# A change to a kernel

A Trainium2 kernel in Tile. Each change is traced through the code before it is run; then its result is given, and at the end why.

## The inputs

From the reference program:

~~~python
D_MODEL = 1024
BATCH = 1
SEQ = 1024
DEPTH = 1
DEC_BATCH = 8
DEC_SEQ = 8
PAST_LEN = 8192
PAGE_SIZE = 128
SSD_EXPAND = 2
SSD_WIDTH = SSD_EXPAND * D_MODEL
SSD_HEAD_DIM = 64
SSD_HEADS = SSD_WIDTH // SSD_HEAD_DIM
SSD_GROUPS = 8
SSD_HEADS_PER_GROUP = SSD_HEADS // SSD_GROUPS
SSD_STATE = 128
SSD_CONV = 4
SSD_CHUNK = 128
SSD_CONV_DIM = SSD_WIDTH + 2 * SSD_GROUPS * SSD_STATE
S5_WIDTH = D_MODEL
S5_GROUP_SIZE = 16
S5_GROUPS = S5_WIDTH // S5_GROUP_SIZE
S5_STATE = 64
DT_MIN = 0.001
DT_MAX = 0.1
NORM_EPS = 1e-6
PROJ_SIZES = (SSD_WIDTH, SSD_CONV_DIM, SSD_HEADS, S5_WIDTH, S5_WIDTH, D_MODEL, D_MODEL)
PROJ_DIM = sum(PROJ_SIZES)
kernel_name = 'hybrid_ssd_s5_gated_decode_step'
_first_inputs = setup_inputs
_narrow_inputs = setup_inputs
~~~

The reference program's inputs, by name, type and shape:

~~~text
x_prompt: float32 [1, 1024, 1024]
x_sample: float32 [8, 8, 1024]
state_conv: float32 [1, 8, 3, 4096]
state_ssm: float32 [1, 8, 32, 64, 128]
state_s5_re: float32 [1, 8, 64, 64]
state_s5_im: float32 [1, 8, 64, 64]
norm_w: float32 [1, 1024]
w_in: float32 [1, 1024, 10272]
conv_w: float32 [1, 4, 4096]
conv_b: float32 [1, 4096]
dt_bias: float32 [1, 32]
A_log: float32 [1, 32]
D_ssd: float32 [1, 32]
ssd_norm_w: float32 [1, 2048]
w_down_ssd: float32 [1, 2048, 1024]
lam_re: float32 [1, 64, 64]
lam_im: float32 [1, 64, 64]
log_dt: float32 [1, 64]
B_re: float32 [1, 64, 64, 16]
B_im: float32 [1, 64, 64, 16]
C_re: float32 [1, 64, 16, 64]
C_im: float32 [1, 64, 16, 64]
D_s5: float32 [1, 1024]
w_glu: float32 [1, 1024, 1024]
b_glu: float32 [1, 1024]
w_down_s5: float32 [1, 1024, 1024]
w_out: float32 [1, 1024, 1024]
final_norm_w: float32 [1024]
~~~

## The kernel

This version passes the check below. Parts that the changes do not touch are left out, as marked.

~~~python
import math
from contextlib import ExitStack
from itertools import chain
import numpy as np
import concourse.bacc as bacc
import concourse.bass as bass
import concourse.tile as tile
from concourse import mybir
from concourse.bass_utils import run_bass_kernel_spmd
F32 = mybir.dt.float32
F32R = mybir.dt.float32r
I32 = mybir.dt.int32
AF = mybir.ActivationFunctionType
ALU = mybir.AluOpType
MUL, ADD, SUB, MAX, MIN = ALU.mult, ALU.add, ALU.subtract, ALU.max, ALU.min
P = 128
TOK = 1088
BLOCKS = ((0, 512), (512, 288), (800, 288))
HALF, QTR = 544, 272
RAW, SQ = 4, 5
RATE_S5 = 1.57
BEFORE = (0, 0, 0, 0, 0, 0, 1, 1, 1, 1, 1, 1, 1, 1, 1, 1, 1, 1)
BESIDE = (2, 1, 1, 1, 2, 1, 1, 2, 1, 1, 3, 1, 2, 1, 1, 0, 2, 1)
AFTER = (2, 1, 2, 2, 1, 2, 2, 1, 2, 2, 1, 2, 3, 0, 0)
WARM = 8
EPS = 1e-6
NOSYNC = mybir.DependencyInfo(mybir.DependencyClass.NoSync, mybir.DependencyReason.DATA)
NEG = -1e30
STORES = {2: ((0, 2), (2, 4), (4, 6), (6, 8)), 5: ((0, 1), (5, 6), (1, 3), (6, 7), (3, 5), (7, 8))}
W_GLU, W_DS5, W_DSSD, W_OUT = 80, 88, 96, 112
C_ID, C_TRI, C_NEG, C_STRI, C_SNEG, C_SBLK, C_EYE, C_ONE, C_R4, C_S3, C_S4 = 0, 128, 256, 384, 448, 512, 576, 592, 720, 724, 728
NCONST = 760
K_NW, K_CW, K_CB, K_SNW, K_BG, K_DS, K_D5, K_DTB, K_AL, K_FW = 0, 8, 136, 168, 184, 192, 208, 216, 248, 280
NPACK = 288
class Ordered:
    def __init__(self, tc, engine):
        self.tc, self.engine, self.last, self.filler = tc, engine, None, None
        self.every, self.count = 1, 0
    def __getattr__(self, name):
        f = getattr(self.engine, name)
        def call(*args, **kw):
            ins = f(*args, **kw).ins
            if self.last is not None:
                self.tc.add_manual_dep(ins, self.last.name, NOSYNC, reason="order")
            self.last = ins
            self.count += 1
            if self.filler and self.count % self.every == 0:
                filler, self.filler = self.filler, None
                next(filler, None)
                self.filler = filler
        return call
class Kernel:
    def __init__(self, ctx, tc, a):
        self.ctx, self.tc, self.a, self.nc = ctx, tc, a, tc.nc
        self.n = 0
        self.pe = Ordered(tc, tc.nc.tensor)
        self.sync0 = Ordered(tc, tc.nc.sync)
        self.side = []
        self.credit = 0.0
        self.sums = self.s0 = None
    def pool(self, name, side=None, **kw):
        p = self.tc.tile_pool(name=name, bufs=1, side=side, reuse_waits="tile", **kw)
        return p
    def name(self, s):
        self.n += 1
        return f"{s}_{self.n}"
    def t(self, pool, shape, tag, bufs=1, dt=F32):
        return pool.tile(shape, dt, tag=tag, bufs=bufs, name=self.name(tag))
    def mm(self, *args, **kw):
        self.pe.matmul(*args, **kw)
    def tr(self, *args):
        self.pe.transpose(*args)
    def psum(self, tag):
        bufs = {"d": 3, "t": 2, "y": 2, "s": 1}[tag]
        return self.pp.tile([P, 512], F32, tag=tag, bufs=bufs, name=self.name("ps" + tag))
# ... lines 76 to 78 left out
        V.tensor_scalar(y.bitcast(I32), v.bitcast(I32), 1, None, op0=ALU.logical_shift_right)
# ... lines 80 to 84 left out
        for _ in range(3):
# ... lines 86 to 91 left out
    def rsqrt(self, pool, v, shape, tag, V=None):
        for y in self.rsqrt_steps(pool, v, shape, tag, V or self.nc.vector):
            pass
        return y
    def weights(self, idx, sync=None, S=None, V=None, cut=0):
        nc = self.nc
        raw = self.t(self.wp, [P, 8, P], "raw", 2)
        hi = self.t(self.wp, [P, 8, P], "whi", 2, F32R)
        lo = self.t(self.wp, [P, 8, P], "wlo", 2, F32R)
        (sync or nc.sync).dma_start(raw, self.a["wt"][idx])
        if S is None:
            for part in (slice(0, cut), slice(cut, 8)) if cut else (slice(0, 8),):
                self.split([x[:, part] for x in (hi, lo, raw)], nc.scalar, nc.vector)
        return hi, lo, raw
    @staticmethod
    def split(w, S, V):
        hi, lo, raw = w
        S.copy(hi, raw)
        V.tensor_tensor(lo, raw, hi.bitcast(F32), op=SUB)
    def dense(self, idx, xh, xl, evac, blocks=BLOCKS, w=None, mid=None):
        wh, wl, _ = w or self.weights(idx)
        n = 8
        for bi, (b0, nb) in enumerate(blocks):
            ps = self.psum("d")
            for k in range(n):
                if mid and k == 4:
                    mid()
                for j, (l, m) in enumerate(((wh, xh), (wl, xh), (wh, xl))):
                    self.mm(ps[:, :nb], l[:, k], m[k][:, b0:b0 + nb],
                            start=k == 0 and j == 0, stop=k == n - 1 and j == 2)
            evac(bi, b0, nb, ps[:, :nb])
            yield nb * len(blocks) / TOK if len(blocks) > 1 else 1
    def drive(self, main, rate=0.0):
        for part in main:
            self.credit += next(rate, 1) if hasattr(rate, "__next__") else rate * (part or 1)
            while self.credit >= 1:
                self.credit -= 1
                self.stage()
    def stage(self):
        while self.side:
            try:
                next(self.side[0])
                return True
            except StopIteration:
                self.side.pop(0)
        return False
    def flush(self):
        while self.stage():
            pass
        self.credit = 0.0
    def cmul_steps(self, E, tmp, shape, ore, oim, ar, ai, br, bi, tag="cm"):
        for o, x, y, op in ((ore, br, bi, SUB), (oim, bi, br, ADD)):
            t1 = self.t(tmp, shape, tag + "1")
            t2 = self.t(tmp, shape, tag + "2")
            E.tensor_tensor(t1, ar, x, op=MUL)
            yield
            E.tensor_tensor(t2, ai, y, op=MUL)
            yield
            E.tensor_tensor(o, t1, t2, op=op)
            yield
    def cmul(self, *args, **kw):
        for _ in self.cmul_steps(*args, **kw):
            pass
    def setup(self):
# ... lines 156 to 158 left out
        self.sg = ctx.enter_context(self.pool("stage", side="left"))
        self.pp = ctx.enter_context(self.pool("psum", space=bass.MemoryType.PSUM))
        self.dp = ctx.enter_context(self.tc.tile_pool(name="dram", bufs=1, space=bass.MemoryType.DRAM))
        self.cn = self.t(self.cp, [P, NCONST], "cn")
# ... lines 163 to 169 left out
        for nm, sh in (("cs", [32, TOK]), ("yz", [16, P, TOK]), ("ssq", [8, TOK]), ("rs", [8, TOK]),
                       ("dt", [P, TOK]), ("sz5", [8, P, TOK]), ("ta", [8, P, TOK]), ("tb", [8, P, TOK]), ("mb", [8, P, TOK])):
            self.d[nm] = [self.dp.tile(sh[1:], F32, tag=f"{nm}{i}", name=f"d_{nm}{i}") for i in range(sh[0])] \
                if len(sh) == 3 else self.dp.tile(sh, F32, tag=nm, name=f"d_{nm}")
    def zt(self):
        return self.t(self.sg, [P, 512], "zt", 3)
    def norm_in(self, tiles, dst, V, params):
        nc, a, pk = self.nc, self.a, self.pk
        S, G = Ordered(self.tc, nc.scalar), Ordered(self.tc, nc.gpsimd)
        sync = self.sync0
        self.hh = [self.t(self.hp, [P, TOK], f"hh{k}", dt=F32R) for k in range(8)]
        self.hl = [self.t(self.hp, [P, TOK], f"hl{k}", dt=F32R) for k in range(8)]
        ws, bank, raw = {}, {}, {}
        W = HALF // 4
        nw = lambda k: pk[:, K_NW + k:K_NW + k + 1]
        sl = lambda h: slice(HALF * h, HALF * h + HALF)
        part = lambda h, b: slice(HALF * h + QTR * b, HALF * h + QTR * b + QTR)
        def weight(j, cuts=(0, 8)):
            ws[j] = [self.t(self.wp, [P, 8, P], tag, 2, dt) for tag, dt in (("whi", F32R), ("wlo", F32R), ("raw", F32))]
            for k in zip(cuts, cuts[1:]):
                sync.dma_start(ws[j][2][:, slice(*k)], a["wt"][tiles[j]][:, slice(*k)])
                yield
        def weight_split(j, k0, k1):
            wh, wl, wr = (x[:, k0:k1] for x in ws[j])
            S.copy(wh, wr)
            V.tensor_tensor(wl, wr, wh.bitcast(F32), op=SUB)
        def product(j, h, k):
            wh, wl, _ = ws[j]
            for b in range(2):
                if k == 0:
                    bank[j, h, b] = self.psum("tdyddtyd"[4 * h + 2 * (j % 2) + b])
                for i, (l, m) in enumerate(((wh, self.hh), (wl, self.hh), (wh, self.hl))):
                    self.mm(bank[j, h, b][:, :QTR], l[:, k], m[k][:, part(h, b)], start=k + i == 0, stop=k == 7 and i == 2)
        def pair(j, h, lag):
            for k in range(8 + lag):
                if k < 8:
                    product(j, h, k)
                if k >= lag:
                    product(j + 1, h, k - lag)
                for jj, kk in ((j, k), (j + 1, k - lag)):
                    if kk == 7:
                        for b in range(2):
                            ps = bank[jj, h, b][:, :QTR]
                            if jj < RAW:
                                raw[jj, h, b] = self.t(p0, [P, QTR], "z", 12)
                                S.copy(raw[jj, h, b], ps)
                            else:
                                self.silu_evac(dst[jj], HALF * h + QTR * b, ps)
                yield
        def some(g, n):
            for _ in range(n):
                next(g, None)
        with ExitStack() as st:
            p0 = st.enter_context(self.pool("p0", side="left"))
            wu = self.t(p0, [P, P], "wu")
            G.memset(wu, 0.0)
            on = self.t(p0, [P, 32], "on")
            S.activation(on, wu[:, :32], AF.Copy, bias=1.0)
            acc = [self.psum("s"), None]
            for _ in range(WARM):
                self.mm(acc[0][:, :P], wu, wu, start=True, stop=True)
            xr, sq, half = {}, {}, {}
            rsb = self.t(p0, [P, TOK], "rsb")
            total = [self.t(p0, [P, HALF], "total", 2) for _ in range(2)]
            def load(h, k):
                xr[h, k] = self.t(p0, [P, HALF], "x", 16)
                sync.dma_start(xr[h, k], a["xt"][:, k, sl(h)])
            def split_hi(k, h):
                S.activation(self.hh[k][:, sl(h)], xr[h, k], AF.Copy, scale=nw(k))
            def split_lo(k, h):
                V.scalar_tensor_tensor(self.hl[k][:, sl(h)], xr[h, k], nw(k), self.hh[k][:, sl(h)].bitcast(F32), op0=MUL, op1=SUB)
            def square(k, h, E, into=None):
                t = sq[h, k] = self.t(p0, [P, HALF], "sq", SQ) if k or into is None else into
                if E is S:
                    S.activation(t, xr[h, k], AF.Square)
                else:
                    E.tensor_tensor(t, xr[h, k], xr[h, k], op=MUL)
                if k and into is not None:
                    G.tensor_tensor(into, into, t, op=ADD)
            def add(h, t, first, last):
                if first:
                    acc[h] = acc[h] or self.psum("s")
                for j in range(4):
                    self.mm(acc[h][32 * j:32 * j + 32, :W], on, t[:, W * j:W * j + W], start=first, stop=last)
            def norms(h):
                v = self.t(p0, [P, W], "v")
                V.tensor_scalar(v, acc[h][:, :W], 1.0 / 1024, EPS, op0=MUL, op1=ADD)
                rs = self.rsqrt(p0, v, [P, W], "r", V)
                half[h] = self.t(p0, [P, 4, W], "sq", SQ)
                V.tensor_tensor(half[h], rs.unsqueeze(1).to_broadcast([P, 4, W]),
                                self.cn[:, C_R4:C_R4 + 4].unsqueeze(2).to_broadcast([P, 4, W]), op=MUL)
            def spread(h, b):
                ps = self.psum("s")
                self.mm(ps[:, :QTR], self.ones, half[h][:, 2 * b:2 * b + 2].rearrange("p j w -> p (j w)"), start=True, stop=True)
                S.copy(rsb[:, part(h, b)], ps[:, :QTR])
            def steps(h, b, tag):
                ps = self.psum(tag)[:, :QTR]
                for k in range(8):
                    j = k % 4
                    self.mm(ps[32 * j:32 * j + 32], wd[:, k], xr[h, k][:, QTR * b:QTR * b + QTR], start=k < 4, stop=k > 3)
                o = self.zt()[:, :QTR]
                V.tensor_tensor(o, ps, rsb[:, part(h, b)], op=MUL)
                sync.dma_start(self.d["dt"][:, part(h, b)], o)
            def gates(h, js):
                todo = []
                for j in js:
                    for b in range(2):
                        z, th = raw[j, h, b], self.zt()[:, :QTR]
                        G.tensor_tensor(z, z, rsb[:, part(h, b)], op=MUL)
                        S.activation(th, z, AF.Tanh, scale=0.5)
                        todo.append((z, th, dst[j][:, part(h, b)]))
                        if len(todo) > 1:
                            gate(*todo.pop(0))
                        yield
                gate(*todo.pop())
            def gate(z, th, out):
                V.scalar_tensor_tensor(z, th, 1.0, z, op0=ADD, op1=MUL)
                sync.dma_start(out, z)
            def finish(h):
                def scale(k):
                    (G if h and k in (1, 3, 5, 6, 7) else V).tensor_tensor(xr[h, k], xr[h, k], rsb[:, sl(h)], op=MUL)
                scale(0)
                scale(1)
                for k in range(8):
                    if k < 6:
                        scale(k + 2)
                    split_hi(k, h)
                    split_lo(k, h)
                    yield
            w0 = weight(0, (0, 2, 8))
            sync.dma_start(pk[:, :8], a["pk"][:, :8])
            load(0, 0)
            next(w0)
            load(0, 1)
            next(w0)
            for k in range(2, 8):
                if k == 3:
                    some(weight(1), 1)
                load(0, k)
            sync.dma_start(self.cn, a["cn"])
            sync.dma_start(pk[:, 8:], a["pk"][:, 8:])
            for k in range(8):
                load(1, k)
            wd = self.t(p0, [P, 8, 32], "wd")
            sync.dma_start(wd, a["wdt"])
            split_hi(0, 0)
            weight_split(0, 0, 2)
            split_lo(0, 0)
            split_hi(1, 0)
            split_lo(1, 0)
            weight_split(0, 2, 8)
            for k in range(2, 8):
                if k == 4:
                    S.copy(ws[1][0], ws[1][2])
                split_hi(k, 0)
                split_lo(k, 0)
                if k == 4:
                    V.tensor_tensor(ws[1][1], ws[1][2], ws[1][0].bitcast(F32), op=SUB)
            for k in range(8):
                square(k, 0, S if k in (3, 5, 7) else G, total[0])
            for k in range(8):
                split_hi(k, 1)
                split_lo(k, 1)
            for k in range(4):
                square(k, 1, G, total[1])
            G.tensor_tensor(wd, wd, pk[:, K_NW:K_NW + 8].unsqueeze(2).to_broadcast([P, 8, 32]), op=MUL)
            A = pair(0, 0, 4)
            some(A, 18)
            some(weight(2), 1)
            some(weight(3), 1)
            A = pair(0, 1, 2)
            for k in range(10):
                some(A, 1)
                if k == 2:
                    add(0, total[0], True, True)
                    next(params)
                    V.filler = params
                    norms(0)
                if k in (7, 8):
                    spread(0, k - 7)
                if k == 7:
                    for kk in range(4, 8):
                        square(kk, 1, S if kk % 2 else G)
                    weight_split(2, 0, 2)
                    weight_split(2, 2, 8)
            some(A, 9)
            weight_split(3, 0, 2)
            weight_split(3, 2, 8)
            steps(0, 0, "d")
            A = pair(2, 0, 4)
            gt = gates(0, (0, 1))
            for k in range(12):
                some(A, 1)
                if k == 1:
                    add(1, total[1], True, False)
                    for kk in range(4, 8):
                        add(1, sq[1, kk], False, kk == 7)
                    norms(1)
                some(gt, 1)
                if k in (7, 8):
                    spread(1, k - 7)
                if k == 10:
                    steps(0, 1, "d")
            some(A, 9)
            V.every = 8
            fA = finish(0)
            gt = chain(gates(1, (0, 1)), gates(0, (2, 3)), gates(1, (2, 3)))
            A = pair(2, 1, 4)
            some(weight(4), 1)
            some(weight(5), 1)
            for k in range(12):
                some(A, 1)
                if k in (3, 8):
                    steps(1, k == 8, "s")
                if k == 7:
                    weight_split(4, 0, 2)
                    weight_split(4, 2, 8)
                some(fA, 1)
                some(gt, k < 5)
            some(A, 9)
            weight_split(5, 0, 2)
            weight_split(5, 2, 8)
            V.every = 1
            for _ in finish(1):
                pass
            V.every = 99
            some(gt, 99)
        V.filler = None
        yield
        for h in range(2):
            yield from pair(4, h, 4)
    def decays(self, p):
        nc, pk, cn = self.nc, self.pk, self.cn
        V, S = nc.vector, nc.scalar
        W = 288
        keep = lambda nm, w=W: self.t(p, [P, w], nm)
        self.dt, self.ncs, self.dec = keep("dt"), keep("ncs"), keep("dec")
        self.etot, self.etots = keep("etot", 256), keep("etots", 256)
        dts = self.t(p, [P, 1115], "xc", 8)
        b1, b2 = (self.t(p, [P, TOK], "ysb", 2) for _ in range(2))
        nc.sync.dma_start(dts[:, :TOK], self.d["dt"])
        yield
        ps = self.psum("t")
        for c in range(9):
            n = P if c < 8 else 64
            self.mm(ps[:n, c * 32:(c + 1) * 32], dts[:, c * P:c * P + n], self.cn[:, C_S4:C_S4 + 32], start=True, stop=True)
        dt = self.dt
        bc = lambda c0: pk[:, c0:c0 + 32].unsqueeze(1).to_broadcast([P, 9, 32])
        v3 = lambda x: x.rearrange("p (c h) -> p c h", h=32)
        v, e, s = (b1[:, W * j:W * j + W] for j in range(3))
        s2, q, da = (b2[:, W * j:W * j + W] for j in range(3))
        nc.gpsimd.memset(v[64:, 256:], 0.0)
        V.tensor_tensor(v3(v)[:, :8], v3(ps[:, :W])[:, :8], bc(K_DTB)[:, :8], op=ADD)
        V.tensor_tensor(v[:64, 256:], ps[:64, 256:W], pk[:64, K_DTB:K_DTB + 32], op=ADD)
        V.scalar_tensor_tensor(e, v, -1.0, v, op0=MUL, op1=MAX)
        S.activation(e, e, AF.Exp, scale=-1.0)
        V.tensor_scalar(s, e, 2.0, None, op0=ADD)
        V.reciprocal(s, s)
        V.tensor_tensor(s, s, e, op=MUL)
        V.tensor_tensor(s2, s, s, op=MUL)
        V.tensor_scalar(q, s2, 1.0 / 17, None, op0=MUL)
        for k in (15, 13, 11, 9, 7, 5, 3):
            V.scalar_tensor_tensor(q, q, 1.0 / k, s2, op0=ADD, op1=MUL)
        V.scalar_tensor_tensor(q, q, 1.0, s, op0=ADD, op1=MUL)
        V.tensor_scalar(v, v, 0.0, None, op0=MAX)
        V.scalar_tensor_tensor(dt, q, 2.0, v, op0=MUL, op1=ADD)
        ea = self.t(p, [P, 256], "xdt", 2)[:, :32]
        S.activation(ea, pk[:, K_AL:K_AL + 32], AF.Exp)
# ... lines 438 to 441 left out
        for _ in range(7):
            yield
        row = self.t(p, [32, 1115], "xc", 8)[:, :TOK]
        for c0 in (0, 4):
            ps = self.psum("y")
            for c in range(4):
                cc = c0 + c
                self.mm(ps[:32, c * P:(c + 1) * P], da[:, cc * 32:(cc + 1) * 32], self.tri, start=True, stop=True)
            V.tensor_copy(row[:, c0 * P:c0 * P + 512], ps[:32])
        ps = self.psum("s")
        self.mm(ps[:32, :64], da[:64, 256:], cn[:64, C_STRI:C_STRI + 64], start=True, stop=True)
        V.tensor_copy(row[:, 1024:], ps[:32, :64])
        nc.sync.dma_start(self.d["cs"], row)
        ps = self.psum("t")
        for b in range(2):
            for j in range(4):
                self.mm(ps[32 * j:32 * j + 32, 32 * b:32 * b + 32], cn[:64, C_STRI + 32 * b:C_STRI + 32 * b + 32], da[:64, 256:],
                        start=True, stop=True)
        self.esm = pk[:, K_DTB:K_DTB + 64].rearrange("p (b h) -> p b h", h=32)
        S.activation(pk[:, K_DTB:K_DTB + 64], ps[:, :64], AF.Exp)
        yield
        cs = self.psum("t")
        self.mm(cs[:, :256], self.tri, da[:, :256], start=True, stop=True)
        V.tensor_scalar(self.ncs[:, :256], cs[:, :256], -1.0, None, op0=MUL)
        css = self.psum("t")
        self.mm(css[:64, :32], cn[:64, C_STRI:C_STRI + 64], da[:64, 256:], start=True, stop=True)
        V.tensor_scalar(self.ncs[:64, 256:], css[:64, :32], -1.0, None, op0=MUL)
        tot = self.psum("y")
        self.mm(tot[:, :256], self.ones, da[:, :256], start=True, stop=True)
        S.activation(self.etot, tot[:, :256], AF.Exp)
        V.tensor_tensor(self.dec[:, :256], tot[:, :256], self.ncs[:, :256], op=ADD)
        tots = self.psum("y")
        self.mm(tots[:64, :32], cn[:64, C_SBLK:C_SBLK + 64], da[:64, 256:], start=True, stop=True)
        V.tensor_tensor(self.dec[:64, 256:], tots[:64, :32], self.ncs[:64, 256:], op=ADD)
        S.activation(self.dec[:, :256], self.dec[:, :256], AF.Exp)
        S.activation(self.dec[:64, 256:], self.dec[:64, 256:], AF.Exp)
        ts = self.psum("s")
        self.mm(ts[:, :256], self.ones[:64], dab.rearrange("p b h -> p (b h)"), start=True, stop=True)
        S.activation(self.etots, ts[:, :256], AF.Exp)
        yield
    def conv_tile(self, p, idx, mt, out):
        nc = self.nc
        V, S, G = nc.vector, nc.scalar, nc.gpsimd
# ... lines 485 to 488 left out
        def evac(bi, b0, nb, ps):
            if bi < 2:
                S.copy(xp[:, 3 + b0:3 + b0 + nb], ps)
            else:
                S.copy(xp[:, 3 + b0:1027], ps[:, :224])
                S.copy(sv[:, :, 3:11], ps[:, 224:].rearrange("p (b t) -> p b t", t=8))
                G.tensor_copy(self.cso[:, mt, 0], xp[:, 1024:1027])
                G.tensor_copy(self.cso[:, mt, 1:9], sv[:, :, 8:11])
                xc = self.t(p, [P, 1115], "xc", 8)
                cw = lambda j: self.cwh[:, mt * 4 + j:mt * 4 + j + 1]
                W = 1112
# ... lines 500 to 506 left out
    def gate_tile(self, p, idx, out):
        nc = self.nc
        sz = self.t(p, [P, TOK], "sz", 3)
        out.append(sz)
        def evac(bi, b0, nb, ps):
            th = self.zt()
            nc.scalar.activation(th[:, :nb], ps, AF.Tanh, scale=0.5)
            nc.vector.scalar_tensor_tensor(sz[:, b0:b0 + nb], th[:, :nb], 1.0, ps, op0=ADD, op1=MUL)
        yield from self.dense(idx, self.hh, self.hl, evac)
    def silu_evac(self, dst, b0, ps, sync=None):
        nc, nb = self.nc, ps.shape[1]
        th = self.zt()
        nc.scalar.activation(th[:, :nb], ps, AF.Tanh, scale=0.5)
        nc.vector.scalar_tensor_tensor(th[:, :nb], th[:, :nb], 1.0, ps, op0=ADD, op1=MUL)
        (sync or nc.sync).dma_start(dst[:, b0:b0 + nb], th[:, :nb])
    def silu_out(self, idx, dst, cut=0):
        w = self.weights(idx, cut=cut)
        yield from self.dense(idx, self.hh, self.hl, lambda bi, b0, nb, ps: self.silu_evac(dst, b0, ps), w=w)
    def tanh_out(self, idx, dst):
        nc = self.nc
        def evac(bi, b0, nb, ps):
            th = self.zt()
            nc.scalar.activation(th[:, :nb], ps, AF.Tanh, scale=0.5)
            nc.sync.dma_start(dst[:, b0:b0 + nb], th[:, :nb])
        yield from self.dense(idx, self.hh, self.hl, evac)
    def ssd(self, p, g, xcs, szs):
        nc, a = self.nc, self.a
        V, S, G = nc.vector, nc.scalar, nc.gpsimd
        x0, x1, Bc, Cc = xcs
        def load(g):
            s0 = self.t(p, [P, 8, 256], "s0")
            nc.sync.dma_start(s0, a["s0"][g])
            return s0
        ys = [self.t(p, [P, TOK], "ysb", 2) for _ in range(2)]
        h4 = lambda x: x.rearrange("p (h q) -> p h q", h=4)
        s0 = self.s0 or load(g)
        state = [None]
        chunk = {}
        def prepare(c):
            smp = c == 8
            L = 64 if smp else P
# ... lines 548 to 551 left out
            if smp:
                xs = []
                for src in (x0, x1, Bc, Cc):
# ... lines 555 to 557 left out
                    xs.append(d)
            else:
                xs = [s[:, cl] for s in (x0, x1, Bc, Cc)]
            pt = self.psum("t")
            for j in range(3):
                self.tr(pt[:L, j * P:(j + 1) * P], xs[j], self.ident)
            self.mm(pt[:L, 384:384 + L], xs[2], xs[3], start=True, stop=True)
            m = self.t(p, [P, 4, L], "msk", 2)
            ng = self.cn[:64, C_SNEG:C_SNEG + 64] if smp else self.neg
            V.tensor_tensor(m[:L], ea[:L], ng.unsqueeze(1).to_broadcast([L, 4, L]), op=ADD)
            for h in range(4):
                S.activation(m[:L, h], m[:L, h], AF.Exp, bias=self.ncs[:L, hc + h:hc + h + 1])
            bt = None if smp else (self.t(p, [P, P], "b3", 2, F32R), self.t(p, [P, P], "bt", 2, F32R))
            if not smp:
                S.copy(bt[0], pt[:, 256:384])
                V.tensor_tensor(bt[1], pt[:, 256:384], bt[0].bitcast(F32), op=SUB)
            xdt = self.t(p, [P, 256], "xdt", 2)
# ... lines 575 to 578 left out
            if 0 < c < 8:
                S.activation(ea, ea, AF.Exp)
                G.tensor_tensor(ea, ea, xs[3].unsqueeze(1).to_broadcast([P, 4, L]), op=MUL)
            if not smp:
                xh, xl = self.t(p, [P, 256], "x3", 2, F32R), self.t(p, [P, 256], "xl", 2, F32R)
                S.copy(xh, xd)
                G.tensor_tensor(xl, xd, xh.bitcast(F32), op=SUB)
                xd = xh, xl
            bx = smp and [stack(h, pt[:, 256:384], xd) for h in range(2)]
            chunk[c] = (L, hc, cl, xs, ea, m, bt, xdt, xd, bx)
        def stack(h, bs, xd):
            own, other, last = (slice(32 * q, 32 * q + 32) for q in (h, 1 - h, 2))
            b3, x3 = self.t(p, [P, P], "b3", 2, F32R)[:96], self.t(p, [P, 256], "x3", 2, F32R)[:96]
            S.copy(b3[own], bs[own])
            S.copy(b3[last], bs[own])
            V.tensor_tensor(b3[other], bs[own], b3[own].bitcast(F32), op=SUB)
            S.copy(x3[own], xd[own])
            S.copy(x3[other], xd[own])
            V.tensor_tensor(x3[last], xd[own], x3[own].bitcast(F32), op=SUB)
            bx = self.t(p, [96, 4, P], "bx", 2, F32R)
            V.tensor_tensor(bx, b3.bitcast(F32).unsqueeze(1).to_broadcast([96, 4, P]),
                            self.cn[:96, C_S3:C_S3 + 4].unsqueeze(2).to_broadcast([96, 4, P]), op=MUL)
            return bx, x3
        def earlier():
            C = chunk[8][3][3]
            ps = self.psum("s")
            for b in range(8):
                self.mm(ps[32 * (b % 4):32 * (b % 4) + 32, 256 * (b // 4):256 * (b // 4) + 256],
                        C[:, 32 * (b // 4):32 * (b // 4) + 32], s0[:, b], start=True, stop=True)
            past = self.t(p, [P, 2, 4, 64], "bca", 2)
            V.tensor_tensor(past, ps.rearrange("p (b h q) -> p b h q", b=2, h=4),
# ... lines 610 to 614 left out
        def outputs(c, past=None):
            L, hc, cl, xs, ea, m, bt, xdt, xd, bx = chunk[c]
            smp = c == 8
            for q in range(2):
                yp = self.psum("y")
                two = [(2 * q + hh, yp[64 * hh:64 * hh + 64, :L]) for hh in range(2)]
                hs = lambda h: slice(64 * h, 64 * h + 64)
                for h, o in two:
                    self.mm(o, xdt[:L, hs(h)], m[:L, h], start=True, stop=c == 0)
                if smp:
                    for b in range(2):
                        for h, o in two:
                            self.mm(o[:, 32 * b:32 * b + 32], past[:, b, h],
                                    self.cn[:, :160].rearrange("p (j c) -> p j c", c=40)[:, :, :8], start=False, stop=b == 1)
                elif c > 0:
                    for h, o in two:
                        self.mm(o, state[0][:, hs(h)], ea[:, h], start=False, stop=True)
                V.scalar_tensor_tensor(ys[q][:, cl], xs[q], self.pk[:, K_DS + 2 * g + q:K_DS + 2 * g + q + 1], yp[:, :L], op0=MUL, op1=ADD)
            if not smp:
                sp = self.psum("s")
                for j, (l, m_) in enumerate(((bt[0], xd[0]), (bt[1], xd[0]), (bt[0], xd[1]))):
                    self.mm(sp[:, :256], l, m_, start=j == 0, stop=j == 2)
                new = self.t(p, [P, 256], "st", 2)
                if c == 0:
                    V.tensor_copy(new, sp[:, :256])
                else:
                    V.tensor_tensor(h4(new), h4(state[0]), self.etot[:, hc:hc + 4].unsqueeze(2).to_broadcast([P, 4, 64]), op=MUL)
                    V.tensor_tensor(new, new, sp[:, :256], op=ADD)
# ... lines 643 to 646 left out
        def round_(r):
            bx, x3 = chunk[8][-1][r]
            for tag, b in ((("s", 0), ("t", 2)), (("y", 0), ("y", 2)))[r]:
                sp = self.psum(tag)
                for j in range(2):
                    self.mm(sp[:, 256 * j:256 * j + 256], bx[:, b + j], x3, start=True, stop=True)
                sv = s0[:, 4 * r + b:4 * r + b + 2].rearrange("p b q -> p (b q)")
                V.tensor_tensor(sv, sv, sp, op=ADD)
# ... lines 655 to 666 left out
        nc.sync.dma_start(a["ssm_s"][g], s0)
        self.s0 = load(g + 1) if g < 7 else None
        prepare(0)
        yield
# ... lines 671 to 676 left out
        for q in range(2):
            V.scalar_tensor_tensor(ys[q], ys[q], 0.5, szs[q], op0=MUL, op1=MUL)
            nc.sync.dma_start(self.d["yz"][2 * g + q], ys[q])
            S.activation(xcs[q][:, :TOK], ys[q], AF.Square)
        n = 1 if g < 7 else 2
        if n == 1:
            G.tensor_tensor(xcs[0][:, :TOK], xcs[0][:, :TOK], xcs[1][:, :TOK], op=ADD)
        def sums():
            ps = self.psum("s")
            for j in range(4):
                for q in range(n):
                    self.mm(ps[32 * j:32 * j + 32, :272], self.ones[:, :32], xcs[q][:, 272 * j:272 * j + 272], start=q == 0, stop=q == n - 1)
            r = self.zt()[:, :272]
            S.copy(r, ps[:, :272])
            for j in range(4):
                nc.sync.dma_start(self.d["ssq"][g:g + 1, 272 * j:272 * j + 272], r[32 * j:32 * j + 1])
        self.sums = sums
    def s5_params(self, p, px, V):
        nc, a = self.nc, self.a
        G = nc.gpsimd
# ... lines 697 to 741 left out
        yield
        step, _ = yield from exp(x, 32, "ex1", False)
        ar = tm("ar")
        V.tensor_tensor(ar[:, :32], lr, step, op=MUL)
# ... lines 746 to 750 left out
        yield
        mag, magm1 = yield from exp(ar, 64, "ex2", True)
        two_pi = 2 * np.pi
        c1 = 6.28125
        c2 = float(np.float32(np.floor((two_pi - c1) * 2 ** 22) / 2 ** 22))
        c3 = float(np.float32(two_pi - c1 - c2))
        def reduce(x):
            n = tm("rn", 32)
            V.tensor_scalar(n, x, 1.0 / two_pi, 12582912.0, op0=MUL, op1=ADD)
            yield
            V.tensor_scalar(n, n, 12582912.0, None, op0=SUB)
            yield
            for c in (c1, c2, c3):
                V.scalar_tensor_tensor(x, n, -c, x, op0=MUL, op1=ADD)
                yield
# ... lines 766 to 770 left out
        V.tensor_scalar(h, ang, 0.5, None, op0=MUL)
        yield
        V.tensor_tensor(h2, h, h, op=MUL)
# ... lines 774 to 779 left out
        V.scalar_tensor_tensor(sn, sn, 1.0, h, op0=ADD, op1=MUL)
# ... lines 781 to 787 left out
        V.scalar_tensor_tensor(sin, cs, 1.0, sn, op0=ADD, op1=MUL)
        yield
        V.tensor_scalar(sin, sin, 2.0, None, op0=MUL)
# ... lines 791 to 793 left out
        V.tensor_scalar(cos, cm1, 1.0, None, op0=ADD)
        yield
        a_re, a_im = tm("a_re"), tm("a_im")
        V.tensor_tensor(a_re, mag, cos, op=MUL)
        yield
        V.tensor_tensor(a_im, mag, sin, op=MUL)
# ... lines 800 to 806 left out
        V.tensor_tensor(den, lr, lr, op=MUL)
        yield
        V.tensor_tensor(t2, li, li, op=MUL)
        yield
        V.tensor_tensor(den, den, t2, op=ADD)
# ... lines 812 to 863 left out
    def u_tile(self, p, i):
        nc = self.nc
        S = nc.scalar
        ub = self.t(p, [P, 8, 136], "ub", 1)
        def evac(bi, b0, nb, ps):
            npr = min(nb, 1024 - b0)
            S.copy(ub[:, :, 8 + b0 // 8:8 + (b0 + npr) // 8], ps[:, :npr].rearrange("p (c j) -> p j c", j=8))
            if npr < nb:
                S.copy(ub[:, :, 0:8], ps[:, npr:].rearrange("p (c j) -> p j c", j=8))
                nc.sync.dma_start(self.ud[i].rearrange("(j k) g c -> (k g) j c", j=8), ub)
        yield from self.dense(48 + i, self.hh, self.hl, evac)
    def s5(self, p):
        nc, a = self.nc, self.a
        V, S, G = nc.vector, nc.scalar, nc.gpsimd
        B = [dict() for _ in range(9)]
        def kernels(i):
# ... lines 880 to 882 left out
            gd = self.dp.tile([P, 240], F32, tag=f"gd{i}", name=f"d_gd{i}")
# ... lines 884 to 886 left out
            CA = self.t(p, [P, 2, 4, 9, 16], "CA", 3)
# ... lines 888 to 904 left out
            yield
            kp = self.psum("t")
            for q in range(4):
                for r in range(2):
# ... lines 909 to 915 left out
            for r in range(2):
                ps = self.psum(("t", "s")[r])
                for q in range(4):
                    self.tr(ps[:, q * P:(q + 1) * P], Bs[:, r, q].rearrange("p j k -> p (j k)"), self.ident)
                S.copy(bT[:, r].rearrange("p q m -> p (q m)"), ps)
            yield
            Tp = b["Tp"] = self.t(p, [P, 8, P], "Tp", 2)
            for j in range(8):
                nc.sync.dma_start(Tp[16 * j:16 * j + 16], gd.rearrange("(g k) c -> k g c", g=8)[:, :, 112 - 16 * j:240 - 16 * j])
        def inputs(i):
            b = B[i]
            ps4 = slice(4 * i, 4 * i + 4)
            U = b["U"] = self.t(p, [P, 8, 136], "U", 2)
# ... lines 929 to 937 left out
            for q2 in range(2):
                for r in range(2):
                    ps = self.psum("yt"[q2])
                    for qq in range(2):
                        q = 2 * q2 + qq
                        for e in range(2):
                            self.mm(ps[64 * e:64 * e + 64, 136 * qq:136 * qq + 136], b["bT"][:, r, q, 64 * e:64 * e + 64],
                                    U[:, 2 * q + e], start=True, stop=True)
                    S.copy(bs[:, r, 2 * q2:2 * q2 + 2].rearrange("p q c -> p (q c)"), ps[:, :272])
                yield
            br = self.t(p, [P, 2, 4, P], "br")
# ... lines 949 to 972 left out
        def outputs(i):
# ... lines 974 to 976 left out
            for q in range(4):
                ps = [self.psum("yt"[q % 2]) for _ in range(2)]
                for e in range(2):
                    self.mm(ps[e][:, :136], Tp[:, 2 * q + e], U[:, 2 * q + e], start=True, stop=False)
                for r in range(2):
                    for e in range(2):
                        rs = slice(64 * e, 64 * e + 64)
                        self.mm(ps[e][:, :136], CAf[rs, r, q, 16:], Sb[rs, r, q, :136], start=False, stop=r == 1)
                for e in range(2):
                    S.copy(yb[:, 2 * q + e], ps[e][:, :136])
                yield
            nc.sync.dma_start(self.yd[i], yb)
        def run(g, n=99):
            for _, _ in zip(range(n), g):
                yield
        ker = [kernels(i) for i in range(8)]
        next(ker[0])
        yield
        yield from run(ker[0])
        for i in range(9):
            if i < 8:
                inp = inputs(i)
                next(inp)
                if i < 7:
                    next(ker[i + 1])
                yield
                yield from run(inp, 2)
# ... lines 1004 to 1011 left out
    def gelu_tile(self, p, i):
        nc = self.nc
        V, S = nc.vector, nc.scalar
        yl = self.t(p, [P, 8, 136], "yl", 2)
        nc.sync.dma_start(yl, self.yd[i].rearrange("(i k) g c -> (k g) i c", i=8))
        yg = self.t(p, [P, TOK], "yg", 2)
        S.activation(yg[:, :1024].rearrange("p (c j) -> p j c", j=8), yl[:, :, 8:], AF.Gelu_apprx_tanh)
        S.activation(yg[:, 1024:].rearrange("p (c j) -> p j c", j=8), yl[:, :, :8], AF.Gelu_apprx_tanh)
        S.copy(self.yh[i], yg)
        V.tensor_tensor(self.yl[i], yg, self.yh[i].bitcast(F32), op=SUB)
    def glu(self, p, gh, gl):
        nc, pk = self.nc, self.pk
        V, S, G = nc.vector, nc.scalar, nc.gpsimd
        bh = self.t(p, [P, 8], "bh")
        V.tensor_scalar(bh, pk[:, K_BG:K_BG + 8], 0.5, None, op0=MUL)
        for m in range(8):
# ... lines 1028 to 1032 left out
            def evac(bi, b0, nb, ps):
                sl = slice(b0, b0 + nb)
                t = self.zt()[:, :nb]
                S.activation(t, ps, AF.Tanh, scale=0.5, bias=bh[:, m:m + 1])
                V.scalar_tensor_tensor(t, t, 1.0, sz[:, sl], op0=ADD, op1=MUL)
                S.activation(gh[m][:, sl], t, AF.Copy, scale=0.25)
                V.scalar_tensor_tensor(gl[m][:, sl], t, 0.25, gh[m][:, sl].bitcast(F32), op0=MUL, op1=SUB)
            yield from self.dense(W_GLU + m, self.yh, self.yl, evac)
    def down_s5(self, gh, gl):
        nc = self.nc
        for m in range(8):
            def evac(bi, b0, nb, ps):
                sl = slice(b0, b0 + nb)
                tb = self.zt()[:, :nb]
                nc.sync.dma_start(tb, self.d["tb"][m][:, sl])
                nc.vector.scalar_tensor_tensor(tb, tb, 1.0, ps, op0=ADD, op1=MUL)
                nc.sync.dma_start(self.d["mb"][m][:, sl], tb)
            yield from self.dense(W_DS5 + m, gh, gl, evac)
    def group_norms(self, p):
        nc = self.nc
        V = nc.vector
        v = self.t(p, [P, 68], "gv")
        flat = lambda d: d.rearrange("g t -> (g t)").rearrange("(p c) -> p c", c=68)
        nc.sync.dma_start(v, flat(self.d["ssq"]))
        V.tensor_scalar(v, v, 1.0 / 256, EPS, op0=MUL, op1=ADD)
        r = self.rsqrt(p, v, [P, 68], "gn")
        nc.sync.dma_start(flat(self.d["rs"]), r)
    def yn_block(self, p, t0, hs, ls):
        nc = self.nc
        V, S = nc.vector, nc.scalar
# ... lines 1063 to 1075 left out
    def down_ssd(self, p, t0, yn, mh, ml):
        nc = self.nc
        V, S = nc.vector, nc.scalar
# ... lines 1079 to 1097 left out
    def out_proj(self, p, t0, mh, ml, last):
        nc, a = self.nc, self.a
        V, S, G = nc.vector, nc.scalar, nc.gpsimd
# ... lines 1101 to 1103 left out
        acc, rp = [None, None], {}
        total = [self.t(p, [P, QTR], "fs", 2) for _ in range(2)]
        W = QTR // 4
        todo = []
        sync = Ordered(self.tc, nc.sync)
        if last:
            V, S = Ordered(self.tc, V), Ordered(self.tc, S)
        def add(q, sqs):
            acc[q] = self.psum("y")
            for sq in sqs:
                for j in range(4):
                    self.mm(acc[q][32 * j:32 * j + 32, :W], self.ones[:, :32], sq[:, W * j:W * j + W],
                            start=sq is sqs[0], stop=sq is sqs[-1])
        def norm(q):
            v = self.t(p, [P, W], "fv", 2)
            V.tensor_scalar(v, acc[q][:, :W], 1.0 / 1024, EPS, op0=MUL, op1=ADD)
            for rs in self.rsqrt_steps(p, v, [P, W], "fr", V):
                yield
            ex[q] = self.t(p, [P, 4, W], "fx", 2)
            V.tensor_tensor(ex[q], rs.unsqueeze(1).to_broadcast([P, 4, W]),
                            self.cn[:, C_R4:C_R4 + 4].unsqueeze(2).to_broadcast([P, 4, W]), op=MUL)
        def spread(q):
            rp[q] = self.psum("t")
            self.mm(rp[q][:, :QTR], self.ones, ex[q].rearrange("p j w -> p (j w)"), start=True, stop=True)
# ... lines 1128 to 1142 left out
        ws, ex, first = {}, {}, []
# ... lines 1144 to 1162 left out
            def mid():
                add(*todo.pop())
                first.append(norm(0))
                for _ in zip(range(5), first[0]):
                    pass
            yield from self.dense(None, mh, ml, evac, blocks=((QTR * q, QTR),), w=ws[m], mid=mid if last and (m, q) == (6, 1) else None)
        def end():
            if last:
                spread(0)
                result(0, 2)
            add(*todo.pop())
            for q in (1,) if last else (0, 1):
                for _ in norm(q):
                    pass
                yield
                spread(q)
                result(q, 5)
        self.ending = end()
    def build(self):
# ... lines 1182 to 1185 left out
        self.ud = [self.dp.tile([P, 8, 136], F32, tag=f"ud{i}", name=f"d_ud{i}") for i in range(8)]
        self.yd = [self.dp.tile([P, 8, 136], F32, tag=f"yd{i}", name=f"d_yd{i}") for i in range(8)]
        p = left.enter_context(self.pool("s5", side="left"))
        V = Ordered(self.tc, nc.vector)
# ... lines 1190 to 1198 left out
        py = left.enter_context(self.pool("s5y", side="left"))
# ... lines 1200 to 1281 left out
    same = j[:, None] // 8 == j[None, :] // 8
# ... lines 1283 to 1292 left out
_PERM = (np.arange(8)[:, None, None] * 128 + np.arange(8)[None, None, :] * 16 + np.arange(16)[None, :, None]).reshape(-1)
def _tiles(w):
    K, M = w.shape
    return w.reshape(K // P, P, M // P, P).transpose(2, 1, 0, 3)
def _pairs(v):
    r = v.reshape((32, 2) + v.shape[1:])
    return np.ascontiguousarray(r.transpose((1, 2, 0) + tuple(range(3, r.ndim))).reshape((P, 32) + v.shape[2:]))
# ... lines 1300 to 1339 left out
_OUTS = {"y": (P, 8, TOK), "conv": (P, 32, 9, 3), "ssm_p": (8, P, 256), "ssm_s": (8, P, 8, 256), "s5o": (P, 2, 32, 9)}
def host_out(r):
    y = np.asarray(r["y"]).transpose(2, 1, 0).reshape(TOK, 1024)
    cv = np.asarray(r["conv"]).transpose(2, 3, 1, 0).reshape(9, 3, 4096)
    sp = np.asarray(r["ssm_p"]).transpose(0, 2, 1).reshape(1, 1, 32, 64, P)
    ss = np.asarray(r["ssm_s"]).transpose(2, 0, 3, 1).reshape(1, 8, 32, 64, P)
    s5 = np.asarray(r["s5o"]).reshape(2, 64, 2, 32, 9).transpose(2, 4, 3, 0, 1).reshape(2, 9, 64, 64)
    c = np.ascontiguousarray
    return (c(y[:1024].reshape(1, 1024, 1024)), c(y[1024:].reshape(8, 8, 1024)), c(cv[:1][None]), c(sp),
            c(s5[0, 8:][None]), c(s5[1, 8:][None]), c(cv[1:][None]), c(ss), c(s5[0, :8][None]), c(s5[1, :8][None]))
def build(tc, nc, a, **kw):
    with ExitStack() as ctx:
        Kernel(ctx, tc, a).build(**kw)
def kernel(**inputs):
    arrays = {k: np.ascontiguousarray(v) for k, v in host_in(**inputs).items()}
    nc = bacc.Bacc("TRN2", target_bir_lowering=False, num_devices=1)
    a = {k: nc.dram_tensor(k, v.shape, mybir.dt.from_np(v.dtype), kind="ExternalInput").ap() for k, v in arrays.items()}
    for k, s in _OUTS.items():
        a[k] = nc.dram_tensor(k, s, F32, kind="ExternalOutput").ap()
    with tile.TileContext(nc) as tc:
        build(tc, nc, a)
    r = run_bass_kernel_spmd(nc, [arrays], core_ids=[0])
    return host_out(r.results[0])
~~~

## The check

Each version is built for the chip and then run in the instruction-level simulator with its race detector on. The run must end, and the outputs must be finite and agree with the reference within bounds. A version can fail by a data race, a semaphore race, a deadlock, NaN or inf, wrong values, a read of memory that it has not written, or a refusal by the build. The simulator fills memory that was never written with NaN and refuses most reads of bytes that still belong to an earlier tile. Tile gives a tile its slot at its first write; tiles of one tag take their slots in the order in which the code first writes them, while other ready work may be reordered; a deadlock over slots is found when the kernel is built.

## Change 1, to the kernel above

~~~diff
--- before.py
+++ after.py
@@ -17,7 +17,7 @@
 TOK = 1088
 BLOCKS = ((0, 512), (512, 288), (800, 288))
 HALF, QTR = 544, 272
-RAW, SQ = 4, 5
+RAW, SQ = 4, 7
 RATE_S5 = 1.57
 BEFORE = (0, 0, 0, 0, 0, 0, 1, 1, 1, 1, 1, 1, 1, 1, 1, 1, 1, 1)
 BESIDE = (2, 1, 1, 1, 2, 1, 1, 2, 1, 1, 3, 1, 2, 1, 1, 0, 2, 1)
@@ -212,7 +212,10 @@
                             ps = bank[jj, h, b][:, :QTR]
                             if jj < RAW:
                                 raw[jj, h, b] = self.t(p0, [P, QTR], "z", 12)
-                                S.copy(raw[jj, h, b], ps)
+                                if jj < 2:
+                                    S.copy(raw[jj, h, b], ps)
+                                else:
+                                    V.tensor_tensor(raw[jj, h, b], ps, rsb[:, part(h, b)], op=MUL)
                             else:
                                 self.silu_evac(dst[jj], HALF * h + QTR * b, ps)
                 yield
@@ -230,7 +233,6 @@
                 self.mm(acc[0][:, :P], wu, wu, start=True, stop=True)
             xr, sq, half = {}, {}, {}
             rsb = self.t(p0, [P, TOK], "rsb")
-            total = [self.t(p0, [P, HALF], "total", 2) for _ in range(2)]
             def load(h, k):
                 xr[h, k] = self.t(p0, [P, HALF], "x", 16)
                 sync.dma_start(xr[h, k], a["xt"][:, k, sl(h)])
@@ -238,19 +240,14 @@
                 S.activation(self.hh[k][:, sl(h)], xr[h, k], AF.Copy, scale=nw(k))
             def split_lo(k, h):
                 V.scalar_tensor_tensor(self.hl[k][:, sl(h)], xr[h, k], nw(k), self.hh[k][:, sl(h)].bitcast(F32), op0=MUL, op1=SUB)
-            def square(k, h, E, into=None):
-                t = sq[h, k] = self.t(p0, [P, HALF], "sq", SQ) if k or into is None else into
-                if E is S:
-                    S.activation(t, xr[h, k], AF.Square)
-                else:
-                    E.tensor_tensor(t, xr[h, k], xr[h, k], op=MUL)
-                if k and into is not None:
-                    G.tensor_tensor(into, into, t, op=ADD)
-            def add(h, t, first, last):
-                if first:
-                    acc[h] = acc[h] or self.psum("s")
-                for j in range(4):
-                    self.mm(acc[h][32 * j:32 * j + 32, :W], on, t[:, W * j:W * j + W], start=first, stop=last)
+            def square(k, h):
+                sq[h, k] = self.t(p0, [P, HALF], "sq", SQ)
+                S.activation(sq[h, k], xr[h, k], AF.Square)
+            def add(h, ks):
+                acc[h] = acc[h] or self.psum("s")
+                for k in ks:
+                    for j in range(4):
+                        self.mm(acc[h][32 * j:32 * j + 32, :W], on, sq[h, k][:, W * j:W * j + W], start=k == 0, stop=k == 7)
             def norms(h):
                 v = self.t(p0, [P, W], "v")
                 V.tensor_scalar(v, acc[h][:, :W], 1.0 / 1024, EPS, op0=MUL, op1=ADD)
@@ -275,7 +272,8 @@
                 for j in js:
                     for b in range(2):
                         z, th = raw[j, h, b], self.zt()[:, :QTR]
-                        G.tensor_tensor(z, z, rsb[:, part(h, b)], op=MUL)
+                        if j < 2:
+                            V.tensor_tensor(z, z, rsb[:, part(h, b)], op=MUL)
                         S.activation(th, z, AF.Tanh, scale=0.5)
                         todo.append((z, th, dst[j][:, part(h, b)]))
                         if len(todo) > 1:
@@ -287,7 +285,7 @@
                 sync.dma_start(out, z)
             def finish(h):
                 def scale(k):
-                    (G if h and k in (1, 3, 5, 6, 7) else V).tensor_tensor(xr[h, k], xr[h, k], rsb[:, sl(h)], op=MUL)
+                    V.tensor_tensor(xr[h, k], xr[h, k], rsb[:, sl(h)], op=MUL)
                 scale(0)
                 scale(1)
                 for k in range(8):
@@ -325,51 +323,50 @@
                 split_lo(k, 0)
                 if k == 4:
                     V.tensor_tensor(ws[1][1], ws[1][2], ws[1][0].bitcast(F32), op=SUB)
-            for k in range(8):
-                square(k, 0, S if k in (3, 5, 7) else G, total[0])
+                if k > 4:
+                    square(k - 5, 0)
             for k in range(8):
                 split_hi(k, 1)
                 split_lo(k, 1)
-            for k in range(4):
-                square(k, 1, G, total[1])
+                if k < 5:
+                    square(k + 3, 0)
             G.tensor_tensor(wd, wd, pk[:, K_NW:K_NW + 8].unsqueeze(2).to_broadcast([P, 8, 32]), op=MUL)
             A = pair(0, 0, 4)
-            some(A, 18)
+            some(A, 10)
+            add(0, range(4))
+            some(A, 2)
+            add(0, range(4, 8))
+            some(A, 9)
+            norms(0)
             some(weight(2), 1)
             some(weight(3), 1)
-            A = pair(0, 1, 2)
-            for k in range(10):
+            A = pair(0, 1, 4)
+            for k in range(8):
+                square(k, 1)
+            for k in range(12):
                 some(A, 1)
-                if k == 2:
-                    add(0, total[0], True, True)
-                    next(params)
-                    V.filler = params
-                    norms(0)
-                if k in (7, 8):
-                    spread(0, k - 7)
+                if k in (6, 7):
+                    spread(0, k - 6)
                 if k == 7:
-                    for kk in range(4, 8):
-                        square(kk, 1, S if kk % 2 else G)
                     weight_split(2, 0, 2)
                     weight_split(2, 2, 8)
+                if k in (5, 9):
+                    add(1, range(k - 5, k - 1))
             some(A, 9)
             weight_split(3, 0, 2)
             weight_split(3, 2, 8)
-            steps(0, 0, "d")
+            next(params)
+            V.filler = params
+            norms(1)
             A = pair(2, 0, 4)
             gt = gates(0, (0, 1))
             for k in range(12):
                 some(A, 1)
-                if k == 1:
-                    add(1, total[1], True, False)
-                    for kk in range(4, 8):
-                        add(1, sq[1, kk], False, kk == 7)
-                    norms(1)
-                some(gt, 1)
-                if k in (7, 8):
-                    spread(1, k - 7)
-                if k == 10:
-                    steps(0, 1, "d")
+                if k in (3, 5):
+                    steps(0, k == 5, "d")
+                if k in (8, 9):
+                    spread(1, k - 8)
+                some(gt, k < 5)
             some(A, 9)
             V.every = 8
             fA = finish(0)
@@ -389,7 +386,6 @@
             some(A, 9)
             weight_split(5, 0, 2)
             weight_split(5, 2, 8)
-            V.every = 1
             for _ in finish(1):
                 pass
             V.every = 99
~~~

### Trace

1. Hunks in order.
 - `RAW, SQ = 4, 7`: tag "sq" grows from 5 to 7 slots of [P, 544] F32.
 - `pair`: for jj 2 and 3 the evacuation becomes a VectorE multiply of `ps` by `rsb`; tag "z" keeps 12 slots.
 - `total` (tag "total", 2 slots) is removed.
 - `square` becomes ScalarE only; `add` takes a range of k and feeds `acc[h]` (PSUM tag "s").
 - `gates`: the multiply runs only for j < 2, on VectorE. `finish`: all scales run on VectorE.
 - Squares of half 0 move into the split loops, and those of half 1 to before the loop of `pair(0, 1, 4)`.
 - `add(0, ...)` and `norms(0)` move into and after `pair(0, 0, 4)`.
 - In `pair(0, 1, 4)`, `spread(0, ·)` runs at k = 6, 7 and `add(1, ...)` at k = 5, 9. `norms(1)` follows that loop.
 - `steps(0, 0)` moves into `pair(2, 0, 4)`; `steps(0, 1)` and `spread(1, ·)` move within it. `V.every = 1` goes, and `params` starts later.

2. Space. "sq" gains 2 x 544 x 4 = 4352 bytes per partition; "total" gives back 2 x 544 x 4 = 4352. The net is zero.

3. Is the new `V.tensor_tensor(raw[jj, h, b], ps, rsb[:, part(h, b)], op=MUL)` legal and fed? It has one PSUM input and one SBUF input, and the Trainium skill's PSUM page allows VectorE at most one tensor input from PSUM. For h = 0, `rsb` is written by `spread(0, 0)` and `spread(0, 1)` in the pair before; for h = 1, by `spread(1, ·)` at k = 8, 9 of `pair(2, 0, 4)`, ahead of `pair(2, 1, 4)`. Every part has a writer in code order.

4. Is each raw tile scaled exactly once? For j 0 and 1, `S.copy` leaves it unscaled and `gates` multiplies under `if j < 2`. For j 2 and 3 the evacuation multiplies and `gates` does not. Once each.

5. Slots of "z": 16 tiles, 12 slots. The order is (0,0),(1,0),(0,1),(1,1),(2,0),(3,0), two tiles each, making 12. Tile 13 is (2,1,0) and needs a tile of (0,0) released. `gates(0, (0, 1))` has four yields; `some(gt, k < 5)` gives five nexts at k = 0 to 4, so its last `gate` is issued inside `pair(2, 0, 4)`, before tile 13. That closes.

6. Slots of "sq" for half 0. The first loop issues `square(k - 5, 0)` at k = 5, 6, 7, so squares 0, 1, 2; the second issues `square(k + 3, 0)` for k = 0 to 4, so 3 to 7. Square 7 is the eighth tile with seven slots, so ScalarE blocks there until one is released. `some(A, 10)` issues pair steps 0 to 9, then `add(0, range(4))` reads sq 0 to 3 on TensorE. Do steps 0 to 9 need anything ScalarE issues after square 7? They read hh and hl of half 0 and `ws[0]`, `ws[1]`, all split earlier. Their banks come from tags t, d, y, d, which have free slots. So add(0) of k = 0 runs, square 7 proceeds, and `add(0, range(4, 8))` follows. No cycle.

7. Slots of "sq" for half 1. `half[0]` is the ninth tile; squares (1, 0) to (1, 7) are 10 to 17. With `half[0]` and sq(1, 0..5) live, seven slots are full, so square (1, 6) blocks ScalarE until `add(1, range(0, 4))` at k = 5, or until `half[0]` is released by `spread(0, 1)`. Pair steps 0 to 5 need banks released by the copies of `pair(0, 0, 4)`, which stand earlier on ScalarE. TensorE therefore reaches the k = 5 add. This part closes.

8. PSUM tag "s". `bufs = {"d": 3, "t": 2, "y": 2, "s": 1}[tag]` gives it one bank. In code order the tiles of "s" are: `acc[0]`, from `acc = [self.psum("s"), None]`; then, in the loop of `pair(0, 1, 4)` (where `spread(0, 1)` at k = 7 takes one more tile, as `spread(0, 0)` does at k = 6):
 - k = 0 to 4: only `some(A, 1)`.
 - k = 5: `if k in (5, 9): add(1, range(k - 5, k - 1))` is add(1, range(0, 4)). `acc[h] = acc[h] or self.psum("s")` takes a new tile because `acc[1]` is None. It waits for `acc[0]`, whose last reader is the first line of `norms(0)`; that is already issued and its inputs are complete, so `acc[1]` gets the bank.
 - k = 6: `spread(0, 0)` does `ps = self.psum("s")` and a matmul into it. The only slot holds `acc[1]`.
 - k = 9: add(1, range(4, 8)) writes `acc[1]` again, with `stop=k == 7`.
 - after the loop: `norms(1)` reads `acc[1][:, :W]`, its last access.

9. Can `acc[1]` be released before the spread? Its release depends on all of its accessors: the adds of k = 5 and k = 9 and the VectorE read in `norms(1)`. That read needs the k = 9 matmuls. Those go through `self.mm`, so through `self.pe`, an `Ordered` wrapper whose `add_manual_dep(ins, self.last.name, ...)` places each TensorE instruction behind the one before it. The spread matmul of k = 6 therefore precedes the adds of k = 9. The cycle is: spread(0, 0) waits for the release of `acc[1]`; the release waits for `norms(1)`; `norms(1)` waits for the adds of k = 9; these stand behind spread(0, 0).

10. Could another order escape? First writes of one tag follow code order, so the spread cannot take the bank ahead of `acc[1]`, and the TensorE chain fixes the order as well. In the earlier code `acc[1]` was first written in `pair(2, 0, 4)`, after both spreads of half 0, and all its adds and `norms(1)` came together at k == 1, so no second "s" tile fell between. Now `spread(0, 0)` and `spread(0, 1)` both fall inside the life of `acc[1]`.

11. Remaining places. `steps(0, ·, "d")` at k = 3 and 5 reads `wd`, `xr[0, ·]` and `rsb` of half 0, and `finish(0)`, which overwrites `xr`, is created afterwards. With `V.every = 1` removed, fewer `params` steps run inside `norm_in`; whether the rest are drained is in left-out lines of build and is not judged. Neither comes before the cycle in step 9.

12. Weighing. The slot cycle on the single "s" bank is certain on every schedule, since code order and the TensorE chain fix both sides. Slot allocation happens while the kernel is built, so it is met before any value is computed. The "sq" pressure in steps 6 and 7 closes. The forecast is a deadlock found at the build, with the matmul of `spread(0, 0)` unable to get its bank.

Verdict before the run: it deadlocks (chance of passing: 3 in 100).

### Result

The version deadlocked.

~~~text
DeadlockException: Deadlock detected!
Tile pss_85_545 (needed by I-546, InstMatmult from kernel.py::42) is waiting for a slot of tag 's' of pool 'psum' (bufs=1); all of that tag's slots are held by pss_84_516.
If the tiles on a line above must be live at the same time, raise bufs= for their tag or give some of them another tag.
  line 1355, in kernel: with tile.TileContext(nc) as tc:
~~~

## Trying a fix

Step 9 of the trace found this: `pss_84_516` is `acc[1]`, which holds the only slot of tag 's' (bufs=1), and `pss_85_545`, needed by I-546, is the tile of `spread(0, 0)`. The half-1 sums need a bank outside 's'; 'y' has one free at k = 5.

~~~diff
--- before.py
+++ after.py
@@ -245,5 +245,5 @@
                 S.activation(sq[h, k], xr[h, k], AF.Square)
             def add(h, ks):
-                acc[h] = acc[h] or self.psum("s")
+                acc[h] = acc[h] or self.psum("y")
                 for k in ks:
                     for j in range(4):
~~~

Only `acc[1]` moves. At k = 5 tag 'y' holds `bank[1, 1, 0]`; the bank of `bank[1, 0, 0]` was freed by copies ahead of the half-1 squares. `bank[3, 0, 0]` then takes the slot of `bank[1, 1, 0]`, and `bank[3, 1, 0]` comes after `norms(1)`. The early add still frees squares before the spread copies. No bank is added. The later start and slower draining of `params` rest on left-out lines; a pass is likely. Chance of passing: 82 in 100.

The patched version passed the check.

The run confirms that `acc[1]` in tag "y" ends the cycle; it was not made on a chip. The patch cures the fault for the check and keeps the early adds. It gives up a free "y" slot: `bank[3, 0, 0]` now waits for `bank[1, 1, 0]` or `acc[1]`, so the forecast's "takes the slot of `bank[1, 1, 0]`" is not fixed. Tag "t" also has a free slot at k = 5.

## Why change 1 failed

A tile's slot is released after all its accessors, and tiles of one tag are first written in code order. Tile supplies both rules; the TensorE chain is the kernel's own, from `Ordered`. With one "s" slot, together they forbid another "s" tile, first written on TensorE, between two groups of adds into `acc[1]`. Before the change all adds of half 1 and `norms(1)` stood together at `k == 1` of `pair(2, 0, 4)`, after both spreads of half 0.

On a chip. The build stops while the instructions are being ordered, so no program exists and nothing reaches a chip.

The trace in hindsight. Step 9 holds and decided it, on the order of "s" tiles that step 8 lists.

Two details need correcting. In step 8 the reader of `acc[0]` is the second line of `norms(0)`, `V.tensor_scalar(v, acc[h][:, :W], ...)`; the first only names `v`.

In step 7 the alternative, `half[0]` released by `spread(0, 1)`, cannot come first. The second spread needs the "s" bank that the copy of `spread(0, 0)` releases, and that copy stands behind square (1, 6) on ScalarE. Only the k = 5 add can free the slot, so on TensorE it has to stay ahead of `spread(0, 1)` while all eight squares are issued up front with seven slots.

The patched version's pass supports the closures of steps 3 to 7, whose lines it keeps. Step 11 left the draining of `params` to left-out lines of build.

To carry over. When an accumulation in a one-slot PSUM tag is split or moved earlier, list every tile of that tag first written between its first matmul and its last reader. If a later access to the accumulation, or work which that access needs, must stand behind that tile's first write, by a chain or by data, the slot never frees. A tile that nothing of the accumulation stands behind only waits.
